# A change to a kernel

A Trainium2 kernel in Tile. Each change is traced through the code before it is run; then its result is given, and at the end why.

## The inputs

From the reference program:

~~~python
D_MODEL = 1024
BATCH = 1
SEQ = 1024
DEPTH = 2
GRID_W = 64
CTX_LEN = 256
N_MIXERS = 2
EPS = 1e-6
CHUNK = 128
A_WIDTH = 2 * D_MODEL
A_GROUPS = 8
A_GROUP_DIM = A_WIDTH // A_GROUPS
HEAD_DIM = 64
N_HEADS = D_MODEL // HEAD_DIM
N_KV_HEADS = 4
Q_PER_KV = N_HEADS // N_KV_HEADS
WINDOW = 128
BLOCK = 128
ROPE_THETA = 10000.0
N_FREQ = HEAD_DIM // 4
QKV_DIM = (N_HEADS + 2 * N_KV_HEADS) * HEAD_DIM
FFN_DIM = 2816
CONV_W = 3
N_LAYERS_A = (DEPTH + 1) // 2
N_LAYERS_B = DEPTH // 2
kernel_name = "hybrid_gmlp_swa_convglu_dit"
_drawn_inputs = setup_inputs
def setup_inputs(seed: int = 0) -> dict:
    key = jax.random.key(seed)
    ks = jax.random.split(key, 24)
    n = lambda k, shape: jax.random.normal(k, shape, jnp.float32)
    D, E, F = D_MODEL, A_WIDTH, FFN_DIM
    return {
        "x": n(ks[0], (BATCH, SEQ, D)),
        "c": n(ks[1], (BATCH, D)),
        "ctx": n(ks[2], (BATCH, CTX_LEN, D)),
        "c_ctx": n(ks[3], (D,)),
        "ada_w": n(ks[4], (DEPTH, D, 6 * D)) * (0.5 * D ** -0.5),
        "ada_b": n(ks[5], (DEPTH, 6 * D)) * 0.01,
        "norm_g": 1.0 + 0.05 * n(ks[6], (DEPTH, 4, D)),
        "a_w_in": n(ks[7], (N_LAYERS_A, D, 2 * E)) * D ** -0.5,
        "a_ln_g": 1.0 + 0.05 * n(ks[8], (N_LAYERS_A, E)),
        "a_ln_b": 0.02 * n(ks[9], (N_LAYERS_A, E)),
        "a_w_s": n(ks[10], (N_LAYERS_A, A_GROUPS, CHUNK, CHUNK)) * CHUNK ** -0.5,
        "a_b_s": 1.0 + 0.05 * n(ks[11], (N_LAYERS_A, A_GROUPS, CHUNK)),
        "a_w_out": n(ks[12], (N_LAYERS_A, E, D)) * E ** -0.5,
        "b_w_qkv": n(ks[13], (N_LAYERS_B, D, QKV_DIM)) * D ** -0.5,
        "b_b_qkv": 0.02 * n(ks[14], (N_LAYERS_B, QKV_DIM)),
        "b_sink": n(ks[15], (N_LAYERS_B, N_HEADS)),
        "b_w_o": n(ks[16], (N_LAYERS_B, N_HEADS * HEAD_DIM, D)) * (N_HEADS * HEAD_DIM) ** -0.5,
        "f_w_up": n(ks[17], (DEPTH, D, 2 * F)) * D ** -0.5,
        "f_conv_w": n(ks[18], (DEPTH, CONV_W, F)) * CONV_W ** -0.5,
        "f_conv_b": 0.02 * n(ks[19], (DEPTH, F)),
        "f_w_down": n(ks[20], (DEPTH, F, D)) * F ** -0.5,
    }
def setup_inputs(seed=0):
    import zlib
    import numpy as np
    out = dict(_drawn_inputs(seed))
    spreads = {}
    factors = {'a_ln_g': 5.141, 'a_ln_b': 8.0, 'a_b_s': 5.321, 'b_sink': 8.0, 'f_conv_b': 7.998}
    for name, (base, spread) in spreads.items():
        noise = np.random.default_rng([zlib.crc32(name.encode()), seed]).standard_normal(out[name].shape)
        drawn = base * np.exp(spread * noise) if base else spread * noise
        out[name] = __import__('jax').numpy.asarray(drawn.astype(out[name].dtype))
    for name, factor in factors.items():
        out[name] = (out[name] * factor).astype(out[name].dtype)
    return out
~~~

## The kernel

This version passes the check below. Parts that the changes do not touch are left out, as marked.

~~~python
from contextlib import ExitStack
import numpy as np
import concourse.bass as bass
import concourse.tile as tile
from concourse import mybir
from concourse.masks import make_identity
from concourse._compat import with_exitstack
F32 = mybir.dt.float32
F32R = mybir.dt.float32r
AF = mybir.ActivationFunctionType
ALU = mybir.AluOpType
P = 128
D = 1024
KD = D // P
# ... lines 15 to 19 left out
EPS = 1e-6
# ... lines 21 to 31 left out
):
    nc = tc.nc
    pins = set()
    class Engine:
        def __init__(self, eng, name):
            self.eng, self.name = eng, name
        def __getattr__(self, op):
            fn = getattr(self.eng, op)
# ... lines 40 to 45 left out
    V, S, G, T = Engine(nc.vector, "V"), Engine(nc.scalar, "S"), Engine(nc.gpsimd, "G"), Engine(nc.tensor, "T")
    Q = Engine(nc.sync, "Q")
    const = ctx.enter_context(tc.tile_pool(name="const", bufs=1))
    sb = ctx.enter_context(tc.tile_pool(name="sb", bufs=1))
    stage_pool = {}
    def open_pool(name, **leads):
# ... lines 52 to 54 left out
        stage_pool["guard"] = tc.tile_pool(name=name, bufs=1, reuse_waits="tile")
# ... lines 56 to 60 left out
    def nm(s):
        uid[0] += 1
        return f"{s}_{uid[0]}"
# ... lines 64 to 66 left out
    def sb_lead(tag):
        n = leads.pop(tag, 0)
        if n:
            G.memset(sb.tile([P, n], F32, name=nm("lead"), tag="lead" + tag, bufs=1), 0.0)
# ... lines 71 to 74 left out
    def lead(tag):
        n = stage_pool["leads"].pop(tag, 0)
        if n:
            G.memset(stage_pool["pool"].tile([P, n], F32, name=nm("lead"), tag="lead" + tag, bufs=1), 0.0)
    def t_tmp(shape=(P, 640), dt=F32):
        return stage_pool["pool"].tile(list(shape), dt, name=nm("tmp"), tag="tmp", bufs=8)
    def t_big(shape, dt=F32R):
        lead("big")
        return stage_pool["pool"].tile(list(shape), dt, name=nm("big"), tag="big", bufs=8)
# ... lines 84 to 89 left out
    def t_acc():
        return stage_pool["pool"].tile([P, 1024], F32, name=nm("acc"), tag="acc", bufs=2)
# ... lines 92 to 136 left out
    G.memset(ones_f, 1.0)
# ... lines 138 to 140 left out
    G.memset(mhalf, -0.5)
    mone = const.tile([P, 2], F32, name="mone")
    G.memset(mone, -1.0)
# ... lines 144 to 148 left out
    slots = {}
    def mod_cols(l, m, s):
        if (l, m) not in slots:
            slots[(l, m)] = len(slots)
        return modc[:, slots[(l, m)], s, :]
    def finish_cols(l, m, s, p, ks):
        dst = mod_cols(l, m, s)[:, ks]
        V.tensor_tensor(out=dst, in0=p, in1=abcols[:, 48 * l + 8 * m:48 * l + 8 * m + 8][:, ks], op=ALU.add)
        if m in (1, 4):
            o = 32 * l + (0 if m == 1 else 16)
            V.scalar_tensor_tensor(out=dst, in0=dst, scalar=1.0, in1=ngcols[:, o:o + 8][:, ks],
                                   op0=ALU.add, op1=ALU.mult)
    def ada_sums(l, m, streams, accs, space=None):
        for k in range(KD):
            raw = (space or t_raw)()
            Q.dma_start(raw, ada_w[l, k * P:(k + 1) * P, m * D:(m + 1) * D])
            for s, acc in zip(streams, accs):
                cc = ccols[:, 8 * s + k:8 * s + k + 1]
                if k == 0:
                    ins = V.tensor_scalar(out=acc, in0=raw, scalar1=cc, scalar2=None, op0=ALU.mult)
                else:
                    ins = V.scalar_tensor_tensor(out=acc, in0=raw, scalar=cc, in1=acc, op0=ALU.mult, op1=ALU.add)
                if space:
                    tc.keep_in_program_order(ins)
            yield
    def ada_gate(l, m, streams, accs, own):
        bb, ng = t_row(), t_row()
        Q.dma_start(bb, ada_b[l, m * D:(m + 1) * D].partition_broadcast(P))
        Q.dma_start(ng, norm_g[l, 1 if m == 2 else 3].partition_broadcast(P))
        for s, acc in zip(streams, accs):
            g = acc if own else t_gate()
            hi, lo = (t_row(F32R), t_row(F32R)) if own else (t_w("wh"), t_w("wl"))
            S.copy(hi, acc)
            V.tensor_sub(lo, acc, hi)
            if own or l == 1:
                yield
            for h in range(2):
                hs = slice(h * 512, (h + 1) * 512)
                p = (psA if own else psB)((P, 512))
                T.matmul(p, ones_r, hi[:, hs], start=True, stop=False)
                T.matmul(p, ones_r, lo[:, hs], start=False, stop=True)
                V.tensor_tensor(out=g[:, hs], in0=p, in1=bb[:, hs], op=ALU.add)
            V.tensor_tensor(out=g, in0=g, in1=ng, op=ALU.mult)
            gates[(l, m, s)] = g
# ... lines 193 to 199 stand in the diff
        acc = t_row()
        Q.dma_start(acc, gsum)
        bb, ng = t_row(), t_row()
        Q.dma_start(bb[0:1, :], ada_b[l:l + 1, m * D:(m + 1) * D])
        Q.dma_start(ng[0:1, :], norm_g[l, 1:2])
        hi, lo = t_row(F32R), t_row(F32R)
        S.copy(hi, acc)
        V.tensor_sub(lo, acc, hi)
        yield
        p = psA()
        for h in range(2):
            hs = slice(h * 512, (h + 1) * 512)
            T.matmul(p[:, h, :], ones_r, hi[:, hs], start=True, stop=False)
            T.matmul(p[:, h, :], ones_r, lo[:, hs], start=False, stop=True)
            V.tensor_tensor(out=acc[0:1, hs], in0=p[0:1, h, :], in1=bb[0:1, hs], op=ALU.add)
        V.tensor_tensor(out=acc[0:1, :], in0=acc[0:1, :], in1=ng[0:1, :], op=ALU.mult)
        Q.dma_start(grow, acc[0:1, :])
        yield
    def gate_back(l, m):
        g = t_gate()
        Q.dma_start(g, grow[0].partition_broadcast(P))
        gates[(l, m, 0)] = g
        yield
    def ada_cols(l, m, streams, accs, wide=False):
        for s, acc in zip(streams, accs):
            if (l, m) == (0, 0):
                p = psB()
                for k in range(KD):
                    T.matmul(p[:, k:k + 1], acc[:, k * P:(k + 1) * P], ones[:, 0:1], start=True, stop=True)
                finish_cols(l, m, s, p[:, 0:KD], slice(0, KD))
                continue
            tot = t_sm(KD)
            pw = psA((P, KD, P)) if wide else None
            for q in range(2):
                p = pw[:, 4 * q:4 * q + 4, :] if wide else psB((P, 4, P))
                for k in range(4):
                    kk = 4 * q + k
                    T.transpose(out=p[:, k, :], in_=acc[:, kk * P:(kk + 1) * P], identity=ident)
                V.tensor_reduce(out=tot[:, 4 * q:4 * q + 4], in_=p, op=ALU.add, axis=mybir.AxisListType.X)
            finish_cols(l, m, s, tot, slice(0, KD))
            if wide:
                yield
        yield
    def ada_steps(l, m, streams, own=False):
        accs = [(t_gate if own else t_acc)() for _ in streams]
        yield from ada_sums(l, m, streams, accs)
        yield from (ada_gate(l, m, streams, accs, own) if m in (2, 5) else ada_cols(l, m, streams, accs))
    gates = {}
    def chain(*gens):
        for g in gens:
            yield from g
    def woven(*gens):
        gens = list(gens)
        while gens:
            gens = [g for g in gens if next(g, 1) is None]
            yield
    def step(gen, n=1):
        for _ in range(n):
            next(gen, None)
    xs = [None] + [dr.tile([10 * P, D], F32, name=f"xs{i}") for i in range(1, 4)]
    xT = [dr.tile([P, KD, 10 * P], F32, name=f"xT{i}") for i in range(4)]
    vscr = [dr.tile([5 * P, E], F32, name=f"vscr{i}") for i in range(2)]
    qscr = dr.tile([SEQ, 2 * D], F32, name="qscr")
    qraw = dr.tile([3, P, 512], F32, name="qraw")
    oscr = dr.tile([P, KD, 2, SEQ], F32, name="oscr")
    actd = dr.tile([NF, P, SEQ + CTX], F32, name="actd")
    woscr = dr.tile([2, KD, P, 2, 512], F32, name="woscr")
    gsum = dr.tile([P, D], F32, name="gsum")
    grow = dr.tile([1, D], F32, name="grow")
    actc = dr.tile([4, NF // 2, P, 512], F32, name="actc")
    def src_row(stage, t):
        if stage == 0:
# ... lines 272 to 278 stand in the diff
            junk = spare.bitcast(mybir.dt.bfloat16)[:, 0:1024]
        r = rstT[:, nrst[0]:nrst[0] + 1]
# ... lines 281 to 292 stand in the diff
        pq = [pw[:, 4 * q:4 * q + 4, :] if wide else psB((P, 4, P)) for q in range(2)]
        for k in range(KD):
            T.transpose(out=pq[k // 4][:, k % 4, :], in_=xn[:, k * P:(k + 1) * P], identity=ident)
        for k in range(KD if mod else 0):
            gg, sh = (mod_cols(mod[0], m, 0 if t < 8 else 1)[:, k:k + 1] for m in (mod[1] + 1, mod[1]))
            if k % 2:
                V.tensor_scalar(out=xt[:, k, :], in0=pq[k // 4][:, k % 4, :], scalar1=gg, scalar2=sh,
                                op0=ALU.mult, op1=ALU.add)
            else:
                S.activation(xt[:, k, :], pq[k // 4][:, k % 4, :], AF.Identity, bias=sh, scale=gg)
        for q in range(0 if mod else 2):
            S.copy(xt[:, 4 * q:4 * q + 4, :], pq[q])
        S.dma_start(xT[stage][:, :, t * P:(t + 1) * P], xt)
        return xt
    def hk(hb, z, k):
        if (z, k // 2) not in hb:
            hb[z, k // 2] = t_big((P, 2, 640))
        return hb[z, k // 2][:, k % 2, :]
    def build(hb, stage, l, mi, segs, zeros, W, on_act=()):
        tms = {}
        def load(k):
            tms[k] = t_tmp()
            for a, b in zeros:
                G.memset(tms[k][:, a:b], 0.0)
            for col, tok, n in segs:
                Q.dma_start(tms[k][:, col:col + n], xT[stage][:, k, tok:tok + n])
        load(0)
        load(1)
        yield
        for k in range(KD):
            if k + 2 < KD:
                load(k + 2)
            tm = tms.pop(k)
            for col, tok, n in segs:
                s = 0 if tok < SEQ else 1
                gg, sh = mod_cols(l, mi + 1, s)[:, k:k + 1], mod_cols(l, mi, s)[:, k:k + 1]
                if k in on_act:
                    S.activation(tm[:, col:col + n], tm[:, col:col + n], AF.Identity, bias=sh, scale=gg)
                else:
                    V.tensor_scalar(out=tm[:, col:col + n], in0=tm[:, col:col + n], scalar1=gg, scalar2=sh,
                                    op0=ALU.mult, op1=ALU.add)
            S.copy(hk(hb, 0, k)[:, 0:W], tm[:, 0:W])
            V.tensor_sub(hk(hb, 1, k)[:, 0:W], tm[:, 0:W], hk(hb, 0, k)[:, 0:W])
            yield
    def up_cols(p, w, hb, c0, hw, halves=(0, 1)):
        wh, wl = w
        for k in range(KD):
            for i, (a, z) in enumerate(((wh, 0), (wh, 1), (wl, 0))):
                b = hk(hb, z, k)
                for h in halves:
                    T.matmul(p[:, h, :hw], a[:, k, :], b[:, c0 + h * hw:c0 + (h + 1) * hw],
                             start=(k == 0 and i == 0), stop=(k == KD - 1 and i == 2))
    def wo_steps():
        for k in range(KD):
            raw = t_raw()
            Q.dma_start(raw, w_o[0, k * P:(k + 1) * P, :])
            hi, lo = t_row(F32R), t_row(F32R)
            S.copy(hi, raw)
            V.tensor_sub(lo, raw, hi)
            for z, (w, eng) in enumerate(((hi, S), (lo, G))):
                eng.dma_start(woscr[:, k, :, z, :].rearrange("h p n -> p h n"),
                              w.bitcast(F32).rearrange("p (h n) -> p h n", h=2))
            yield
    active, mode = [], {"wide": False, "late": False}
    def tick():
        for gen in list(active):
            if next(gen, 1):
                active.remove(gen)
    def flushes(wide=False):
        while active:
            mode["wide"] = wide
            tick()
            mode["wide"] = False
            yield
    def opened(n):
        for _ in range(n):
            yield
        mode["late"] = True
    def gated(p, gate, y, part, junk):
# ... lines 372 to 378 stand in the diff
        Q.dma_start(xr, src_row(stage, t))
        y = t_row()
        ss = EPS
        for h in range(2):
            hs = slice(h * 512, (h + 1) * 512)
            ss = gated(banks[h], gate[:, hs], y[:, hs], ss, y.bitcast(mybir.dt.bfloat16)[:, 1024 * h:1024 * h + 512])
        yield 0
        r = t_sm(1)
        G.tensor_tensor(out=r, in0=ss, in1=mhalf, op=ALU.pow)
        V.scalar_tensor_tensor(out=xr, in0=y, scalar=r, in1=xr, op0=ALU.mult, op1=ALU.add)
        yield 0
        normed(xr, y, y)
        S.dma_start(xs[stage + 1][t * P:(t + 1) * P, :], xr)
        for _ in range(1 + rest):
            yield 0
        while mod and not mode["late"]:
            yield 0
        xt = flip(stage + 1, t, y, mode["wide"], mod)
        on_flip(t, xt)
    def post_norm(stage, t, y, gate, on_flip=None, spare=None, mod=None, own=False):
        xr = t_row()
        Q.dma_start(xr, src_row(stage, t))
        r = rstd_of(y, t_row() if own else None)
        yield 0
        z = t_row() if spare and not own else y
        scaled = V.scalar_tensor_tensor(out=z, in0=y, scalar=r, in1=gate, op0=ALU.mult, op1=ALU.mult)
        y = z
        if stage != 2:
            tc.keep_in_program_order(scaled)
        V.tensor_tensor(out=xr, in0=xr, in1=y, op=ALU.add)
# ... lines 409 to 416 stand in the diff
    def lazy_y():
        box = []
        def y():
            if not box:
                box.append(t_y())
            return box[0]
        return y
    def down_group(w, f0, nf, acts, joff, y, first, order, last=None, build=iter(()), mids=(), own={}):
        units = {}
        def get(h, u):
            if (h, u) not in units:
                n = min(2, nf - 2 * u)
                units[(h, u)] = w_rows(w, (f0 + 2 * u) * P, h * 512)
            return units[(h, u)]
        part = {}
        def mms(h, i, fs):
            if (h, i) not in part:
                part[(h, i)] = psB()
            j = joff[i]
            for f in fs:
                wh, wl = get(h, f // 2)
                ah, al = acts[f // 2]
                mm3(part[(h, i)], ah[:, f % 2, j:j + P], al[:, f % 2, j:j + P], wh[:, f % 2, :], wl[:, f % 2, :],
                    f == 0, f == nf - 1)
        def one(h, i, f0=0):
            mms(h, i, range(f0, nf))
            p = part.pop((h, i))
            hs = slice(h * 512, (h + 1) * 512)
            yv = y()[:, i, hs]
            if first:
                S.copy(yv, p)
            else:
                V.tensor_tensor(out=own[i][:, hs] if i in own else yv, in0=p, in1=yv, op=ALU.add)
        lead = {i: nf - 2 for i in order[:3]} if last is not None else {}
        step(build)
        if mids:
            mids[0]()
            for i in lead:
                mms(0, i, range(2))
            mids[1]()
            for i in lead:
                mms(0, i, range(2, lead[i]))
        else:
            for i in lead:
                mms(0, i, range(lead[i]))
        seq = [(h, i) for h in range(2) for i in order]
        if own:
            seq = [(0, i) for i in order[:3]] + [(1, i) for i in order] + [(0, i) for i in order[3:]]
        for n, (h, i) in enumerate(seq):
            if n and h < seq[n - 1][0]:
                units.clear()
            one(h, i, lead.get(i, 0) if h == 0 else 0)
            step(build)
            if last is not None:
                last(i, i not in [j for _, j in seq[n + 1:]])
    def finisher(stage, tiles, y, gate, order, on_flip=None, mod=None, own={}):
        def last(i, whole):
            t = tiles[i]
            if mod:
                for pn in held:
                    next(pn, None)
            elif whole:
                tick()
            if not whole:
                return
            pn = post_norm(stage, t, own.get(i, y()[:, i, :]), gate(t), on_flip, mod is not None, mod, i in own)
            next(pn)
            if not mod:
                active.append(pn)
                return
            held.append(pn)
            if len(held) > 3:
                active.append(pn)
            if i in own:
                next(pn)
        held = []
        return last
    LAT, MIX = [0, 1, 2, 3, 4], [5, 6, 7, 8, 9]
    hb0 = {}
    xn0 = t_y()
    pins.update("VSTQ")
    pA0 = psA()
    pl0 = [psB() for _ in range(4)] + [pA0[:, 0, :]]
    class AdaBlock:
        def __init__(self, k0, nk):
            self.k0, self.nk = k0, nk
            wd = nk * P
            kc = 4 // nk
            self.rvs = []
            for kq in range(KD // kc):
                rv = t_act((P, kc, 2, wd), F32)
                for s in range(2):
                    Q.dma_start(
                        rv[:, :, s, :],
                        ada_w[0, kq * kc * P:(kq + 1) * kc * P, s * D + k0 * P:s * D + k0 * P + wd]
                        .rearrange("(k p) n -> p k n", p=P))
                self.rvs += [rv[:, k] for k in range(kc)]
            self.av = t_acc()[:, 0:2 * wd].rearrange("p (s n) -> p s n", s=2)
        def accum(self, ks):
            for k in ks:
                cc = ccols[:, k:k + 1]
                if k == 0:
                    V.tensor_scalar(out=self.av, in0=self.rvs[k], scalar1=cc, scalar2=None, op0=ALU.mult)
                else:
                    V.scalar_tensor_tensor(out=self.av, in0=self.rvs[k], scalar=cc, in1=self.av,
                                           op0=ALU.mult, op1=ALU.add)
        def total(self):
            k0, nk = self.k0, self.nk
            p = pts[k0][:, 1, 256:256 + 2 * nk]
            for s in range(2):
                for n in range(nk):
                    T.matmul(p[:, s * nk + n:s * nk + n + 1], self.av[:, s, n * P:(n + 1) * P], ones[:, 0:1],
                             start=True, stop=True)
        def finish(self):
            k0, nk = self.k0, self.nk
            p = pts[k0][:, 1, 256:256 + 2 * nk]
            for s in (1, 0):
                finish_cols(0, s, 0, p[:, s * nk:(s + 1) * nk], slice(k0, k0 + nk))
    raws, w0, pts, tms = {}, {}, {}, {}
# ... lines 536 to 562 left out
    def head_mm(k, part):
        wh, wl = w0[0, k // 2]
        a, b = ((0, 0), (0, 1), (1, 0))[part]
        for i in range(5):
            T.matmul(pl0[i], hk(hb0, b, k)[:, i * P:(i + 1) * P], (wh, wl)[a][:, k % 2, :],
                     start=(k == 0 and part == 0), stop=(k == KD - 1 and part == 2))
# ... lines 569 to 584 left out
    for i, t in enumerate(LAT):
        r = rstd_of(xn0[:, i, :])
        V.tensor_scalar(out=xn0[:, i, :], in0=xn0[:, i, :], scalar1=r, scalar2=None, op0=ALU.mult)
# ... lines 588 to 690 left out
    wsc = [t_row(F32R, (P, 4, 2, P)) for _ in range(2)]
    Bs = [t_row(shape=(P, 8, P)) for _ in range(2)]
    def prep_ws():
# ... lines 694 to 711 left out
        for f in range(16):
            V.scalar_tensor_tensor(out=Bs[f // 8][:, f % 8, :], in0=p[:, f // 2, :],
                                   scalar=cols["lnb"][:, f:f + 1], in1=bb[:, f // 2 * P:(f // 2 + 1) * P],
                                   op0=ALU.mult, op1=ALU.add)
        yield
    def gmlp(si, hb, tiles, gate, extra, between, pre_last, on_flip=None, head=None, order=(0, 1, 2, 3, 4), mod=None):
# ... lines 718 to 722 left out
        for nb in range(4):
            if nb or not head:
                pA = psA()
                pl = [psB() for _ in range(4)] + [pA[:, 0, :]]
# ... lines 727 to 751 left out
        G.tensor_scalar(out=rs, in0=mv[:, :, 1], scalar1=EPS, scalar2=None, op0=ALU.add)
        G.tensor_tensor(out=rs, in0=rs, in1=mhalf.to_broadcast([P, 5]), op=ALU.pow)
        V.scalar_tensor_tensor(out=nmr, in0=mv[:, :, 0], scalar=-1.0, in1=rs, op0=ALU.mult, op1=ALU.mult)
# ... lines 755 to 757 left out
        def v_load(f):
            vs = t_row(shape=(P, 5, P))
            Q.dma_start(vs, vscr[si][:, f * P:(f + 1) * P].rearrange("(i p) c -> p i c", p=P))
            for i in range(5):
                G.tensor_scalar(out=vs[:, i, :], in0=vs[:, i, :], scalar1=rs[:, i:i + 1],
                                scalar2=nmr[:, i:i + 1], op0=ALU.mult, op1=ALU.add)
# ... lines 764 to 776 left out
        def s_part(f, wide=False):
# ... lines 778 to 784 left out
            else:
                pq = [psB((P, 2, 2 * P)) for _ in range(3)]
# ... lines 787 to 793 left out
            for z in (1, 0):
                for q in range(3):
                    n = min(2, 5 - 2 * q)
                    sq = s[:, 2 * q:2 * q + n, :]
                    V.scalar_tensor_tensor(out=sq, in0=pq[q][:, 0:n, z * P:(z + 1) * P], scalar=lg,
                                           in1=Bf.unsqueeze(1).to_broadcast([P, n, P]) if z else sq,
                                           op0=ALU.mult, op1=ALU.add)
            sf = s.rearrange("p a b -> p (a b)")
            V.tensor_tensor(out=sf, in0=sf, in1=uf, op=ALU.mult)
# ... lines 803 to 829 left out
        own = {order[-1]: t_row()} if mod else {}
        group(3, finisher(0, tiles, y, gate, order, on_flip, mod, own), pre_last(),
              (lambda: s_part(14, True), lambda: s_part(15, True)), own)
    COMBOS = ("a11", "s2", "s1", "s3", "a12", "a22", "s4")
    def split_into(dst, src):
        S.copy(dst[0], src)
        V.tensor_sub(dst[1], src, dst[0])
# ... lines 837 to 842 left out
    def weights(l, f, out, plain, loaded=None):
        wa, wb = loaded or raw_pair(l, f)
        def pair(*parts):
            hi, lo = t_w("wh"), t_w("wl")
            o = 0
            for src, names in parts:
                n = src.shape[-1]
                split_into((hi[:, o:o + n], lo[:, o:o + n]), src)
# ... lines 851 to 863 left out
        G.tensor_tensor(out=t1, in0=b12, in1=b11, op=ALU.subtract)
        G.tensor_tensor(out=t3, in0=b22, in1=b12, op=ALU.subtract)
# ... lines 866 to 876 left out
    def lat_ffn(l, stage, n0, halos, gate, between, steady, ctx=None, after=None):
# ... lines 878 to 911 left out
        def put(n, c, g, src):
            split_into([one_group(n, c, z, g) for z in range(2)], src)
        def lead_half(g):
            for c in range(2):
                r = t_row(shape=(P, 2, 2, 256))
                for q in range(2):
                    Q.dma_start(r[:, q], xT[stage][:, 4 * q + 2 * c:4 * q + 2 * c + 2, g * 512:g * 512 + 256])
# ... lines 919 to 923 left out
        def combine(g, led=False):
            tts = {}
            def load(c):
                tts[c] = [t_row(shape=(P, 2, 512)) for _ in range(2)]
                for q in range(2):
                    Q.dma_start(tts[c][q], xT[stage][:, 4 * q + 2 * c:4 * q + 2 * c + 2, g * 512:(g + 1) * 512])
# ... lines 930 to 934 left out
            for c in range(2):
                tt = tts.pop(c)
                (a11, a21), (a12, a22) = [(t[:, :, 0:256], t[:, :, 256:512]) for t in tt]
                uw = [t_row(shape=(P, 2, 2, 256)) for _ in range(2)]
# ... lines 939 to 979 left out
        def conv_gate(f, a, N, b, where):
            c = t_row()[:, 0:N]
            S.activation(c, a[:, 1:1 + N], AF.Identity, bias=cb[:, f:f + 1], scale=cw[:, NF + f:NF + f + 1])
            V.scalar_tensor_tensor(out=c, in0=a[:, 0:N], scalar=cw[:, f:f + 1], in1=c, op0=ALU.mult, op1=ALU.add)
            V.scalar_tensor_tensor(out=c, in0=a[:, 2:2 + N], scalar=cw[:, 2 * NF + f:2 * NF + f + 1], in1=c,
                                   op0=ALU.mult, op1=ALU.add)
            def rest():
                S.activation(c, c, AF.Gelu_apprx_tanh)
                cv = c.rearrange("p (h n) -> p h n", n=256) if len(b.shape) == 3 else c
                V.tensor_tensor(out=cv, in0=cv, in1=b, op=ALU.mult)
# ... lines 990 to 1012 left out
        def lead_in():
# ... lines 1014 to 1018 left out
            def halves(src):
                hl = [t_w("w" + z) for z in "hl"]
                split_into(hl, src)
# ... lines 1022 to 1049 left out
        def up_ctx(f, nxt, fill):
            W, more = next_weights(nxt)
            banks = [psB() for _ in range(2)]
            for bank, names in zip(banks, (("b11", "b21"), ("b12", "b22"))):
# ... lines 1054 to 1058 left out
                if bank is banks[0]:
                    a = t_edged(1028)
                    for e in (0, 1 + CTX):
                        G.memset(a[:, e:e + 1], 0.0)
# ... lines 1063 to 1067 left out
        def up_plain(f, nxt, fill):
# ... lines 1069 to 1071 left out
            for pair_, half in ((("b11", "b21"), X), (("b12", "b22"), Y)):
                for q in range(2):
                    for k in range(4):
# ... lines 1075 to 1079 left out
                        for out, src in ((half[:, 0:256 + lead], first), ((X2 if half is X else Y2)[:, 0:256], second)):
                            st, sp = q == 0 and k == 0, q == 1 and k == 3
                            xh, xl = (t[:, kk, :] for t in src)
# ... lines 1083 to 1087 left out
                if half is X:
                    a = t_edged(1028)
                    G.memset(a[:, 0:1], 0.0)
# ... lines 1091 to 1093 left out
                    G.tensor_copy(keep[:, f:f + 1], a[:, 512:513])
            step(more, 9)
            conv_gate(f, a, 512, pY[:, :, 0:256], 0)
        def up(f, groups, nxt):
# ... lines 1098 to 1137 left out
            if groups[0] == 0:
                G.memset(a[:, 0:1], 0.0)
            else:
                G.tensor_copy(a[:, 0:1], keep[:, f:f + 1])
            G.memset(a[:, 1 + N:2 + N], 0.0)
# ... lines 1143 to 1162 left out
        else:
            for _ in combine(0):
# ... lines 1165 to 1190 left out
        left = down_blocks(l, stage, gate, pairs, pair_sums(len(pairs) - 1, *pairs[-1]), early, ctx is not None)
        if ctx is not None:
            ctx_down(l, stage, gate, after, pairs, *left)
    def down_blocks(l, stage, gate, pairs, rest, early, inner):
# ... lines 1195 to 1204 left out
        first = [(a_tile("h"), a_tile("l")) for _ in range(3)]
# ... lines 1206 to 1210 left out
        def w_part(dst, g, second, h):
            for j, m in enumerate(members[g]):
                f = pairs[m][second]
                Q.dma_start(dst[:, j * 512:(j + 1) * 512], w_down[l][f * P:(f + 1) * P, h * 512:(h + 1) * 512])
# ... lines 1215 to 1220 left out
        def fetch(p, g):
# ... lines 1222 to 1240 left out
            if p == "p1":
                src = r1[g]
            elif p == "p6":
                V.tensor_sub(r1[g][:, 0:n], r12[g][:, 0:n], r1[g][:, 0:n])
                src = t_row()
                V.tensor_sub(src[:, 0:n], r22[g][:, 0:n], r1[g][:, 0:n])
            elif p == "p7":
                src = t_row()
                V.tensor_sub(src[:, 0:n], r22[g][:, 0:n], r12[g][:, 0:n])
            elif p == "p5":
                src = r1[g]
            elif p == "p3":
                src = r22[g]
            else:
                src = t_row()
                w_part(src, g, 1, 0)
                if p == "p4":
                    V.tensor_sub(src[:, 0:n], src[:, 0:n], r22[g][:, 0:n])
                    V.tensor_tensor(out=src[:, 0:n], in0=src[:, 0:n], in1=r1[g][:, 0:n], op=ALU.add)
# ... lines 1260 to 1264 left out
            else:
                wl = [t_w("w" + z) for z in "hl"]
                split_into([t[:, 0:n] for t in wl], src[:, 0:n])
            ready[p, g] = hl, wl
        def mms(bank, p, g, js, i, first, last):
            (ah, al), (wh, wl) = ready[p, g]
            for j in js:
                ws = slice(j * 512, (j + 1) * 512)
                tk = slice(j * 512 + i * P, j * 512 + (i + 1) * P)
                T.matmul(bank, ah[:, tk], wh[:, ws], start=first, stop=False, skip_group_check=True)
                T.matmul(bank, ah[:, tk], wl[:, ws], start=False, stop=False, skip_group_check=True)
                T.matmul(bank, al[:, tk], wh[:, ws], start=False, stop=last and j == js[-1], skip_group_check=True)
                first = False
        pa = [psA() for _ in range(2)]
        A = [pa[i // 2][:, i % 2, :] for i in range(4)]
        B = {}
        def after(p, i):
            hi, lo = ys[i], ys[i + 4]
            if p == "p1":
                S.copy(s1[i], A[i])
            elif p == "p2":
                parts[i] = gated(A[i], gate(i)[:, 0:512], hi[:, 0:512], EPS, junk(512))
            elif p == "p6":
                V.tensor_tensor(out=hi[:, 512:1024], in0=B[i], in1=s1[i], op=ALU.add)
            elif p == "p7":
                V.tensor_tensor(out=lo[:, 512:1024], in0=B[i], in1=s1[i], op=ALU.add)
            elif p == "p4":
                V.tensor_tensor(out=lo[:, 0:512], in0=B[i], in1=s1[i], op=ALU.add)
            elif p == "p5":
                V.tensor_tensor(out=lo[:, 512:1024], in0=C[i], in1=lo[:, 512:1024], op=ALU.add)
            else:
                V.tensor_tensor(out=hi[:, 512:1024], in0=C[i], in1=hi[:, 512:1024], op=ALU.add)
        def junk(n):
            return pool.tile([P, 1024], mybir.dt.bfloat16, name=nm("junk"), tag="junk", bufs=2)[:, 0:n]
        def leave(t, ss):
            if inner:
                active.append(lat_tail(stage, t, ys[t], ss, flips))
                return
            xr = t_row()
            Q.dma_start(xr[:, 0:1024], src_row(stage, t))
            r = t_sm(1)
            G.tensor_tensor(out=r, in0=ss, in1=mhalf, op=ALU.pow)
            for q in range(2):
                hs = slice(q * 512, (q + 1) * 512)
                V.scalar_tensor_tensor(out=xr[:, hs], in0=ys[t][:, hs], scalar=r, in1=xr[:, hs],
                                       op0=ALU.mult, op1=ALU.add)
                Q.dma_start(out[0, t * P:(t + 1) * P, hs], xr[:, hs])
# ... lines 1312 to 1319 stand in the diff
        seq = [(p, g) for p in order for g in range(NG)]
        TAIL = 3
        got = 0
        for n, (p, g) in enumerate(seq[:-TAIL]):
            while got < min(n + 3, len(seq)):
                fetch(*seq[got])
                got += 1
            if g == 0:
                if p == "p6":
                    B = [psB() for _ in range(4)]
                elif p == "p5":
                    pc = [psA() for _ in range(2)]
                    C = [pc[i // 2][:, i % 2, :] for i in range(4)]
            banks = A if p in ("p1", "p2") else B if p in ("p6", "p7", "p4") else C
            fresh = g == 0 and p in ("p1", "p6", "p5")
            for j in range(len(members[g])):
                for i in range(4):
                    last = g == NG - 1 and j == len(members[g]) - 1
                    mms(banks[i], p, g, [j], i, fresh and j == 0, last)
                    if last:
                        after(p, i)
            if p == "p5" and g == NG - 1:
                chores += range(4, 8)
            elif chores:
                lower(chores.pop(0))
            if p == "p1" and g > 1:
                step(rest, 2)
            if inner and (p, g) == ("p3", 0):
                for r, (c, z) in enumerate(((0, 0), (0, 1), (1, 0), (1, 1))):
                    rows[c, z, 0] = kept("r1%d" % (r + 2))
                    w_part(rows[c, z, 0], c, z, 0)
            if inner:
                tick()
        while got < len(seq):
            fetch(*seq[got])
            got += 1
        for i in (0, 2, 1, 3):
            while chores and not inner:
                lower(chores.pop(0))
            for p, g in seq[-TAIL:]:
                mms(C[i], p, g, list(range(len(members[g]))), i, False, g == NG - 1)
            after("p3", i)
            ss = gated(ys[i][:, 512:1024], gate(i)[:, 512:1024], ys[i][:, 512:1024], parts[i], junk(512))
            leave(i, ss)
            if inner:
                tick()
        for t in chores:
            lower(t)
        rows.update({(g, 0, 1): r for g, r in enumerate(r12)})
        rows.update({(g, 1, 1): r22[g] for g in range(2)})
        return members, rows, w_part, flips
    def lat_tail(stage, t, y, ss, flips):
        xr = t_row()
        Q.dma_start(xr, src_row(stage, t))
        r = t_sm(1)
# ... lines 1375 to 1386 stand in the diff
                return
            n = min(4, NF - k)
            raw = t_raw()
            Q.dma_start(raw[:, 0:n * CTX].rearrange("p (k c) -> p k c", k=n),
                        actd[k:k + n, :, SEQ:].rearrange("k p c -> p k c"))
            hl = (t_w("wh"), t_w("wl")) if k == 0 else (t_row(F32R), t_row(F32R))
            S.copy(hl[0][:, 0:n * CTX], raw[:, 0:n * CTX])
            V.tensor_sub(hl[1][:, 0:n * CTX], raw[:, 0:n * CTX], hl[0][:, 0:n * CTX])
            ac.update({k + j: [t[:, j * CTX:(j + 1) * CTX] for t in hl] for j in range(n)})
        load(0)
        seen = 0
        for g in range(len(members)):
            for z in range(2):
                fs = [pairs[m][z] for m in members[g]]
                n = 512 * len(fs)
                if z and g + 1 < len(members):
                    load(4 * g + 4)
                ws = []
                for h in range(2):
                    raw = rows.get((g, z, h))
                    if raw is None:
                        raw = t_raw()
                        w_part(raw, g, z, h)
                    ws.append((t_w("wh"), t_w("wl")))
                    split_into([t[:, 0:n] for t in ws[h]], raw[:, 0:n])
                for h in range(2):
                    hi, lo = ws[h]
                    for j, f in enumerate(fs):
                        hs = slice(j * 512, (j + 1) * 512)
                        for i in range(2):
                            tk = slice(i * P, (i + 1) * P)
                            mm3(banks[i][h], ac[f][0][:, tk], ac[f][1][:, tk], hi[:, hs], lo[:, hs],
                                g == 0 and z == 0 and j == 0, seen + j == NF - 1)
                    if h == 0 and len(fs) < 2:
                        continue
# ... lines 1422 to 1428 stand in the diff
        for i in range(2):
            active.append(late_norm(stage, 8 + i, banks[i], gate(8 + i), None, lambda t, xt: None, 2))
        tick()
        for _ in build_h:
            pass
    hold = {}
    def gate_of(l, m):
        return lambda t: gates[(l, m, 0 if t < 8 else 1)]
    def flip0():
        xr = {}
        for n in range(len(MIX) + 1):
            if n < len(MIX):
                xr[n] = t_row()
                Q.dma_start(xr[n], src_row(0, MIX[n]))
                normed(xr[n], xr[n])
            if n >= 1:
                flip(0, MIX[n - 1], xr[n - 1], True)
            yield
    def pre_b0():
        hold["h"] = {}
        return build(hold["h"], 0, 0, 0, [(0, 5 * P, 3 * P), (3 * P, SEQ, 256)], [], 640)
    gmlp(0, hb0, LAT, gate_of(0, 2),
         chain(ada_steps(0, 0, (1,)), ada_steps(0, 1, (1,)), ada_steps(0, 2, (0, 1)), ada_steps(1, 3, (0,)),
               ada_steps(1, 4, (0,))),
         chain(more_cols(), prep_ws(), flip0()), pre_b0, head=(pl0, w0_next))
    ctx_h = {"done": set(), "W": {}}
    def first_weights():
        for _ in range(9):
            yield
        yield from weights(0, 0, ctx_h["W"], True)
    def on_ctx(t, xt):
        if t < 8:
            return
        if not ctx_h["done"]:
            for q in range(2):
                for z in range(2):
                    ctx_h[z, q] = t_row(F32R, (P, 4, CTX))
        ctx_h["done"].add(t)
        cs = slice((t - 8) * P, (t - 7) * P)
        for q in range(2):
            S.copy(ctx_h[0, q][:, :, cs], xt[:, 4 * q:4 * q + 4, :])
            V.tensor_sub(ctx_h[1, q][:, :, cs], xt[:, 4 * q:4 * q + 4, :], ctx_h[0, q][:, :, cs])
    gmlp(1, hold["h"], MIX, gate_of(0, 2), chain(ada_steps(0, 3, (0, 1)), ada_steps(0, 4, (0, 1)), ada_steps(1, 0, (0, 1)), ada_steps(1, 1, (0, 1))),
         flushes(True), lambda: woven(first_weights(), gate_sums(1, 2)), on_ctx, order=(3, 4, 0, 1, 2), mod=(0, 3))
# ... lines 1473 to 1484 left out
    kst = [t_act((P, 5, 256), F32) for _ in range(2)]
    def rope_apply(dst, src, t, nh, scaled):
        o = 64 if scaled else 0
        Sb = rp[:, t, o + 32:o + 64].unsqueeze(1).to_broadcast([P, nh, 32])
        sv = src.rearrange("p (h j d) -> p h j d", j=2, d=32)
        dv = dst.rearrange("p (h j d) -> p h j d", j=2, d=32)
        w1 = t_tmp((P, 2, nh, 32))
        G.tensor_tensor(out=w1[:, 0], in0=sv[:, :, 1, :], in1=Sb, op=ALU.mult)
        G.tensor_tensor(out=w1[:, 1], in0=sv[:, :, 0, :], in1=Sb, op=ALU.mult)
        Cc = rp[:, t, o:o + 32].unsqueeze(1).unsqueeze(1).to_broadcast([P, nh, 2, 32])
        V.tensor_tensor(out=dv, in0=sv, in1=Cc, op=ALU.mult)
        V.tensor_tensor(out=dv[:, :, 0, :], in0=dv[:, :, 0, :], in1=w1[:, 0], op=ALU.subtract)
        V.tensor_tensor(out=dv[:, :, 1, :], in0=dv[:, :, 1, :], in1=w1[:, 1], op=ALU.add)
    kdup = {}
    def prep_k(t, kd=None):
# ... lines 1500 to 1502 left out
        for j in range(2):
            G.tensor_copy(kd[:, :, j, :], kv)
# ... lines 1505 to 1520 left out
        V.tensor_tensor(out=w, in0=w, in1=bqk[:, blk * 512:(blk + 1) * 512], op=ALU.add)
# ... lines 1522 to 1530 left out
    def run_post(n=1):
        for _ in range(n):
# ... lines 1533 to 1602 left out
    def first_k(g):
        KH[g], KL[g] = t_big((P, 1280)), t_big((P, 1280))
# ... lines 1605 to 1637 left out
    G.memset(maskw, 0.0)
    mask = maskw[:, 256:640]
    G.affine_select(out=mask, in_=mask, compare_op=ALU.is_ge, fill=BIG, base=0,
                    pattern=[[1, 384]], channel_multiplier=-1)
    G.affine_select(out=mask, in_=mask, compare_op=ALU.is_ge, fill=BIG, base=256,
# ... lines 1643 to 1647 left out
    V.tensor_scalar(out=nsnk, in0=snk, scalar1=-1.0, scalar2=None, op0=ALU.mult)
    pairs = [(j, g, pr) for j in range(8) for g in range(4) for pr in range(2)]
    HEAD = 2
    def softmax(Pt, mx, es, dn, h0, NK):
        G.tensor_tensor(out=es, in0=snk[:, h0:h0 + 2], in1=mx[:, 0:2], op=ALU.add)
# ... lines 1653 to 1656 left out
        G.tensor_tensor(out=dn, in0=dn, in1=es, op=ALU.add)
        G.tensor_tensor(out=dn, in0=dn, in1=mone, op=ALU.pow)
        for h in range(2):
            G.tensor_scalar(out=Pt[h][:, 0:NK], in0=Pt[h][:, 0:NK], scalar1=dn[:, h:h + 1], scalar2=0.0,
                            op0=ALU.mult, op1=ALU.add)
    def merged(j, g, pr):
        return 8 <= 8 * j + 2 * g + pr < NM
    def att_a(j, g, pr):
# ... lines 1665 to 1671 left out
        if merged(j, g, pr):
            for h in range(2):
                lh = qs[:, 2 * pr + h, :]
                sl = psA()
                for dst, c in ((sl[:, 0, 0:256], 1024), (sl[:, 0, 256:512], k0 * P), (sl[:, 1, 0:P], k0 * P + 256)):
                    n = dst.shape[-1]
                    T.matmul(dst, lh, KH[g][:, c:c + n], start=True, stop=False)
                    T.matmul(dst, lh, KL[g][:, c:c + n], start=False, stop=True)
# ... lines 1680 to 1749 left out
    def o_steps(tiles):
# ... lines 1751 to 1782 left out
        for i in range(nt):
            active.append(post_norm(2, tiles[i], ys[i], gates[(1, 2, 0)], on_flip=on4, mod=(1, 3)))
# ... lines 1785 to 1830 left out
    def last_o():
        tiles = sorted(last_rows)
        acc = [psA() for _ in range(2)]
        for k in range(KD):
# ... lines 1835 to 1839 left out
            for i, t in enumerate(tiles):
                oh, ol_ = last_rows[t]
                for h in range(2):
                    hs = slice(h * 512, (h + 1) * 512)
                    mm3(acc[h][:, i, :], oh[:, k, :], ol_[:, k, :], hi[:, hs], lo[:, hs], k == 0, k == KD - 1)
            tick()
            yield
        for i, t in enumerate(tiles):
            active.append(late_norm(2, t, [acc[h][:, i, :] for h in range(2)], gates[(1, 2, 0)], (1, 3), on4))
# ... lines 1849 to 1865 left out
def kernel(**inputs):
# ... lines 1867 to 1869 left out
    from concourse import mybir as _mybir
    from concourse.bass_utils import run_bass_kernel_spmd as _run
# ... lines 1872 to 1887 left out
~~~

## The check

Each version is built for the chip and then run in the instruction-level simulator with its race detector on. The run must end, and the outputs must be finite and agree with the reference within bounds. A version can fail by a data race, a semaphore race, a deadlock, NaN or inf, wrong values, a read of memory that it has not written, or a refusal by the build. The simulator fills memory that was never written with NaN and refuses most reads of bytes that still belong to an earlier tile. Tile gives a tile its slot at its first write; tiles of one tag take their slots in the order in which the code first writes them, while other ready work may be reordered; a deadlock over slots is found when the kernel is built.

## Change 1, to the kernel above

~~~diff
--- before.py
+++ after.py
@@ -193,7 +193,7 @@
         yield
     def gate_sums(l, m):
         acc = t_acc()
-        yield from ada_sums(l, m, (0,), [acc])
+        yield from ada_sums(l, m, (0,), [acc], lambda: t_big((P, 1024), F32))
         S.dma_start(gsum, acc)
         yield
     def gate_row(l, m):
@@ -272,7 +272,7 @@
             return x_in[0, t * P:(t + 1) * P, :] if t < 8 else ctx_in[0, (t - 8) * P:(t - 7) * P, :]
         return xs[stage][t * P:(t + 1) * P, :]
     nrst = [0]
-    def rstd_of(src, spare=None):
+    def rstd_of(src, spare=None, eng=G):
         if spare is None:
             junk = t_tmp((P, 1024), mybir.dt.bfloat16)
         else:
@@ -281,12 +281,12 @@
         nrst[0] += 1
         ss = t_sm(1)
         S.activation(junk, src, AF.Square, accum_out=ss)
-        G.tensor_scalar(out=ss, in0=ss, scalar1=1.0 / D, scalar2=EPS, op0=ALU.mult, op1=ALU.add)
+        eng.tensor_scalar(out=ss, in0=ss, scalar1=1.0 / D, scalar2=EPS, op0=ALU.mult, op1=ALU.add)
         G.tensor_tensor(out=r, in0=ss, in1=mhalf, op=ALU.pow)
         return r
-    def normed(src, dst, spare=None):
-        r = rstd_of(src, spare)
-        G.tensor_scalar(out=dst, in0=src, scalar1=r, scalar2=0.0, op0=ALU.mult, op1=ALU.add)
+    def normed(src, dst, spare=None, eng=G):
+        r = rstd_of(src, spare, eng)
+        eng.tensor_scalar(out=dst, in0=src, scalar1=r, scalar2=0.0, op0=ALU.mult, op1=ALU.add)
     def flip(stage, t, xn, wide=False, mod=None):
         xt = t_row(shape=(P, KD, P))
         pw = psA((P, KD, P)) if wide else None
@@ -372,7 +372,7 @@
         ss = t_sm(1)
         S.activation(junk, p, AF.Square, accum_out=ss)
         tc.keep_in_program_order(V.tensor_tensor(out=y, in0=p, in1=gate, op=ALU.mult))
-        G.tensor_scalar(out=ss, in0=ss, scalar1=1.0 / D, scalar2=part, op0=ALU.mult, op1=ALU.add)
+        V.tensor_scalar(out=ss, in0=ss, scalar1=1.0 / D, scalar2=part, op0=ALU.mult, op1=ALU.add)
         return ss
     def late_norm(stage, t, banks, gate, mod, on_flip, rest=0):
         xr = t_row()
@@ -409,8 +409,8 @@
         yield 0
         normed(xr, y, y if spare else None)
         S.dma_start(xs[stage + 1][t * P:(t + 1) * P, :], xr)
-        yield 0
-        yield 0
+        for _ in range(3 if mod and stage == 0 and t < 8 else 2):
+            yield 0
         xt = flip(stage + 1, t, y, mode["wide"], mod)
         if on_flip:
             on_flip(t, xt)
@@ -1312,8 +1312,8 @@
         def lower(t):
             ss = t_sm(1)
             S.activation(junk(1024), ys[t], AF.Square, accum_out=ss)
-            G.tensor_scalar(out=ss, in0=ss, scalar1=1.0 / D, scalar2=EPS, op0=ALU.mult, op1=ALU.add)
             V.tensor_tensor(out=ys[t], in0=ys[t], in1=gate(t), op=ALU.mult)
+            V.tensor_scalar(out=ss, in0=ss, scalar1=1.0 / D, scalar2=EPS, op0=ALU.mult, op1=ALU.add)
             leave(t, ss)
         parts, flips, chores, rows = {}, {}, [], {}
         order = ("p1", "p2", "p6", "p7", "p4", "p5", "p3")
@@ -1375,12 +1375,12 @@
         G.tensor_tensor(out=r, in0=ss, in1=mhalf, op=ALU.pow)
         V.scalar_tensor_tensor(out=xr, in0=y, scalar=r, in1=xr, op0=ALU.mult, op1=ALU.add)
         yield 0
-        normed(xr, y, y)
+        normed(xr, y, y, V)
         S.dma_start(xs[stage + 1][t * P:(t + 1) * P, :], xr)
         flips[t] = lambda: flip(stage + 1, t, y, True)
     def ctx_down(l, stage, gate, after, pairs, members, rows, w_part, flips):
         banks = [[psB() for h in range(2)] for i in range(2)]
-        ac, turn, place = {}, {1: 4, 2: 5, 3: 6, 4: 0, 6: 2, 8: 1, 10: 3, 11: 7}, 0
+        ac, turn, place = {}, {1: 4, 2: 5, 3: 6, 4: 0, 5: 2, 6: 1, 8: 3, 9: 7}, 0
         build_h = after()
         def load(k):
             if k >= NF:
@@ -1422,7 +1422,7 @@
                     tick()
                     if place in turn:
                         flips.pop(turn[place])()
-                    if place > 10:
+                    if place > 9:
                         step(build_h)
                     place += 1
                 seen += len(fs)
~~~

### Trace

1. The hunks, in order.
- `gate_sums`: the raw tiles of `ada_sums` move from `t_raw` to `t_big((P, 1024), F32)`, tag "big", 8 slots. The `if space:` branch now pins the Vector operations.
- `rstd_of` and `normed`: a new `eng=G` argument moves two `tensor_scalar` calls.
- `gated`: the `ss` scaling moves from G to V.
- `post_norm`: two yields before `flip` become three when `mod and stage == 0 and t < 8`.
- `lower`: the `ss` scaling moves to V, after the gate product.
- `lat_tail`: `normed(xr, y, y, V)`.
- `ctx_down`: `turn` keys become 1,2,3,4,5,6,8,9, and `place > 10` becomes `place > 9`.

2. Does the big tile fit its tag? It takes 1024 × 4 = 4096 bytes per partition, while `hk` writes `t_big((P, 2, 640))`, 5120 bytes, under the same tag. The slots do not grow.

3. Can the big slots close a cycle? `gmlp(1)` holds eight: z in 0..1 and k // 2 in 0..3. `gate_sums(1, 2)` takes eight more, k = 0..7, each filled by `Q.dma_start(raw, ...)`, and each raw waits until one of the eight slots is free, the first one until one of the tiles that `gmlp(1)` holds is released. The readers of those tiles are the `up_cols` matmuls. The calls for f = 14 and 15 are in left-out lines; the `mids` lambdas of the last group call only `s_part`, whose printed part reads `pq`, `Bf` and `uf`. Nothing printed puts a reader of `hb` after the first raw, so no cycle can be shown. The pinned V operation waits on a DMA, which waits on earlier matmuls.

4. Does `gsum` still get written? `woven` advances `gate_sums` once per `step(build)`. `down_group` makes one step first and one per item of `seq`, which has 3 + 5 + 2 = 10 items: 11 steps. Steps 1 to 8 run k = 0..7, and step 9 runs `S.dma_start(gsum, acc)`. It is written.

5. Moved engines. `ss`, `r` and `part` are `[P, 1]` SBUF values, `xr` and `y` are SBUF rows, and `scalar2=part` is EPS or such a column. The Trainium skill's VectorE page allows `[P, 1]` scalar operands, and two of them need one dtype. Here there is at most one. That page also warns that a same-engine read after a write needs a semaphore; Tile generates those. In `lower`, `ss` is written by S, then scaled by V, then read by G in `leave`. The order by data is intact.

6. `post_norm`: does every generator still reach `flip`? The yields, counted from the printed body and the hunk, are: one after `rstd_of`; one at line 409 before `normed`; then two, formerly, before `flip`. That made four yields, so the fifth `next` ran `flip`. With three, five yields stand before it, so the sixth `next` runs it. The condition holds for stage 0, `mod=(0, 3)`, t < 8: in `gmlp(1)`, tiles 5, 6 and 7 of `MIX`.

7. Who supplies the `next` calls there? `finisher.last` does, and with `mod` set every call runs `for pn in held: next(pn, None)`. A new generator receives `next(pn)` and enters `held`; it enters `active` only under `if len(held) > 3`. So the first three made live on calls of `last` alone.

8. The sequence, by hand. `order=(3, 4, 0, 1, 2)` and `own = {2: ...}`, so `seq` is n0 (0,3), n1 (0,4), n2 (0,0), n3 (1,3), n4 (1,4), n5 (1,0), n6 (1,1), n7 (1,2), n8 (0,1), n9 (0,2). A tile is whole when its index does not recur: i=3 at n3, 4 at n4, 0 at n5, 1 at n8, 2 at n9.
- n3 makes tile 8 (next 1). n4, n5, n6 bring nexts 2, 3, 4; n7 brings next 5. For t = 8 there are still four yields, so `flip` runs at n7.
- n4 makes tile 9; n8 is its fifth next, and `flip` runs.
- n5 makes tile 5 (next 1); n6, n7, n8, n9 bring nexts 2, 3, 4, 5. Before the change, next 5 at n9 ran `flip`. Now it stops at the fifth yield.
- n8 makes tile 6, fourth in `held`, so it goes to `active`. n9 makes tile 7, also put in `active`. Later ticks finish these.

9. Could tile 5 get a sixth `next` elsewhere? At n5, `len(held)` is 3 after the append, and 3 > 3 is false, so it is not in `active`, and `tick()` walks only `list(active)`. `held` is local to `finisher`, and n9 is the last call of `last` in this group. `group`'s own body is left out, but it is handed `own`. If the plain order were used instead, tile 9 would be made at n6 and receive only four nexts by n9, so the version that passes would already lose its flip. The own order is therefore the one in force, and the generator of tile 5 is abandoned.

10. What is lost? `flip(1, 5, ...)` contains `S.dma_start(xT[stage][:, :, t * P:(t + 1) * P], xt)`. The columns 640 to 767 of `xT[1]` have no other printed writer: `flip0` writes `xT[0]`, and tiles 0 to 4 come from `gmlp(0)`. `xs[1]` rows of tile 5 are written, since that store precedes the yields.

11. Who reads those columns? The latent FFN of layer 0 loads `xT[stage][:, 4 * q + 2 * c:..., g * 512:(g + 1) * 512]` in `combine`; for g = 1 that spans 512 to 1023 and includes 640 to 767. With stage 1 those DRAM bytes were never written, and the simulator holds NaN there.

12. Remaining place: `ctx_down`. NF is 2816 / 128 = 22, hence 11 pairs. Taking `down_blocks`' two pairs per group, there are five groups of four passes of the h loop and one short group that skips h = 0, about 22 places. All keys up to 9 are met, and the turn values 4,5,6,0,2,1,3,7 cover tiles 0..7 once. The latest lowered tail, tile 7, pops at place 9, after ample ticks for its few yields. Nothing fails here on the printed lines.

13. Weighing. The lost `flip` is certain on every schedule, because it is a fault of instruction generation: the instructions are never emitted. The big-slot reuse is at most an unproved possibility. The first symptom expected is the load of unwritten `xT[1]` columns in the layer 0 FFN. If that load is let through, NaN follows in the FFN and the outputs. The forecast is a read of memory never written, with NaN as the nearest alternative label.

Verdict before the run: it reads memory that it has not written, or goes out of bounds (chance of passing: 6 in 100).

### Result

The version produced NaN or inf.

~~~text
NonfiniteError: xT1_96 has 32768 nan elements, 25%
~~~

## Trying a fix

Step 9 found it: tile 5's generator is abandoned. A `combine` load for g = 1 reads 128 × 2 × 512 = 131072 elements of `xT1_96`; tile 5's 128 columns are 32768, the 25%. Tile 5 must `flip` on its fifth next; tiles 6 and 7 can keep three yields.

~~~diff
--- before.py
+++ after.py
@@ -410,5 +410,5 @@
         normed(xr, y, y if spare else None)
         S.dma_start(xs[stage + 1][t * P:(t + 1) * P, :], xr)
-        for _ in range(3 if mod and stage == 0 and t < 8 else 2):
+        for _ in range(3 if mod and stage == 0 and 5 < t < 8 else 2):
             yield 0
         xt = flip(stage + 1, t, y, mode["wide"], mod)
~~~

Tile 5 gets its fifth next at n9 and flips there, as in the version that passed. Tiles 6 and 7 are in `active`; the failing load spans their columns too, yet only one tile's worth was NaN, so their later flips came in time. The restored flip takes a row tile and PSUM slots beside the pinned `gate_sums` operations, which could close a slot cycle, and the early stop may have hidden a later fault. Both seem less likely than a pass. Chance of passing: 86 in 100.

The patched version passed the check.

The run confirms that a flip for tile 5 on its fifth `next` restores the missing columns; it was not run on a chip. The patch cures the fault and gives up the extra yield for tile 5 alone. "Tile 5 must `flip` on its fifth next" is too strong: handing its generator to `active` in `finisher` could supply a sixth. The moved scalings and the new `turn` passed only together, so none is proven alone.

## Why change 1 failed

The deciding rule comes from the code: a generator emits its instructions only as far as its `next` calls take it, and no wait can order a store that was never emitted. Before the change tile 5 was protected by an exact match: four yields before `flip`, and five calls in `last`. A chip would be harmed too: the store is absent from the program, and the FFN would read stale DRAM (not run).

The trace in hindsight. The cause was reached, though the failure was first named as a read of unwritten memory; step 13 held NaN as its alternative.

Steps 6 to 9 decided it, and their counts for tile 5 stand. Step 11 names the load whose NaN share fits the message. False: step 13, "The forecast is a read of memory never written"; the reported failure is NaN.

Steps 3, 9 and 12 rested partly on left-out lines. Step 3's doubt about the big slots is settled: the failing version got through the build, and the patched version passed with that hunk. The NaN share does not decide step 9's order, since under the plain order tile 5 would also be third in `held` and left unfinished; the own order rests on step 9's argument that the passing kernel would otherwise lose tile 9's `flip`. Step 3 also named too few readers of the big tiles: `build` itself reads `hk(hb, 0, k)` in its `V.tensor_sub`.

To carry over. When a yield is added to a generator that is advanced by counted calls, count the `next` calls each instance gets, and check that any instance left unfinished is handed to a list that something still drains.
